# A change to a kernel

A Trainium2 kernel in raw Bass. Each change is traced through the code before it is run; then its result is given, and at the end why.

## The inputs

From the reference program:

~~~python
D_MODEL = 1024
BATCH = 1
SEQ = 512
DEPTH = 2
CHUNK = 64
D_MIX = D_MODEL
N_Q_HEADS = 8
N_KV_HEADS = 2
HEAD_DIM = 64
D_ATTN = N_Q_HEADS * HEAD_DIM
D_KV = N_KV_HEADS * HEAD_DIM
WINDOW = 128
WINDOW_CHUNKS = WINDOW // CHUNK
D_CONV = D_MIX // 4
CONV_WIDTH = 31
D_SC = D_MIX // 4
SC_WIDTH = 3
N_IN = D_ATTN + 2 * D_KV + 2 * D_CONV + 3 * D_SC
D_FF = 2816
RMS_EPS = 1e-6
LN_EPS = 1e-5
NEG_INF = -1e30
kernel_name = "hybrid_conformer_shortconv_swa_sink_encoder"
_drawn_inputs = setup_inputs
def setup_inputs(seed: int = 0) -> dict:
    key = jax.random.key(seed)
    ks = jax.random.split(key, 16)
    nrm = jax.random.normal
    f32 = jnp.float32
    x = nrm(ks[0], (BATCH, SEQ, D_MODEL), f32)
    g_norm = 1.0 + 0.02 * nrm(ks[1], (DEPTH, 3, D_MODEL), f32)
    w_ff_gate = nrm(ks[2], (DEPTH, 2, D_MODEL, D_FF), f32) * D_MODEL ** -0.5
    w_ff_up = nrm(ks[3], (DEPTH, 2, D_MODEL, D_FF), f32) * D_MODEL ** -0.5
    w_ff_down = nrm(ks[4], (DEPTH, 2, D_FF, D_MODEL), f32) * D_FF ** -0.5
    w_in = nrm(ks[5], (DEPTH, D_MODEL, N_IN), f32) * D_MODEL ** -0.5
    w_dw31 = nrm(ks[6], (DEPTH, CONV_WIDTH, D_CONV), f32) * CONV_WIDTH ** -0.5
    b_dw31 = 0.02 * nrm(ks[7], (DEPTH, D_CONV), f32)
    g_ln_conv = 1.0 + 0.02 * nrm(ks[8], (DEPTH, D_CONV), f32)
    b_ln_conv = 0.02 * nrm(ks[9], (DEPTH, D_CONV), f32)
    w_sc3 = nrm(ks[10], (DEPTH, SC_WIDTH, D_SC), f32) * SC_WIDTH ** -0.5
    sinks = 0.5 * nrm(ks[11], (DEPTH, N_Q_HEADS), f32)
    g_grp = 1.0 + 0.02 * nrm(ks[12], (DEPTH, D_MIX), f32)
    w_out = nrm(ks[13], (DEPTH, D_MIX, D_MODEL), f32) * D_MIX ** -0.5
    g_final = 1.0 + 0.02 * nrm(ks[14], (D_MODEL,), f32)
    return {"x": x, "g_norm": g_norm, "w_ff_gate": w_ff_gate, "w_ff_up": w_ff_up,
            "w_ff_down": w_ff_down, "w_in": w_in, "w_dw31": w_dw31, "b_dw31": b_dw31,
            "g_ln_conv": g_ln_conv, "b_ln_conv": b_ln_conv, "w_sc3": w_sc3, "sinks": sinks,
            "g_grp": g_grp, "w_out": w_out, "g_final": g_final}
def setup_inputs(seed=0):
    import zlib
    import numpy as np
    out = dict(_drawn_inputs(seed))
    spreads = {}
    factors = {'g_ln_conv': 4.74, 'b_ln_conv': 4.794, 'sinks': 8.0, 'g_grp': 2.827, 'g_final': 2.886}
    for name, (base, spread) in spreads.items():
        noise = np.random.default_rng([zlib.crc32(name.encode()), seed]).standard_normal(out[name].shape)
        drawn = base * np.exp(spread * noise) if base else spread * noise
        out[name] = __import__('jax').numpy.asarray(drawn.astype(out[name].dtype))
    for name, factor in factors.items():
        out[name] = (out[name] * factor).astype(out[name].dtype)
    return out
~~~

## The kernel

This version passes the check below. Parts that the changes do not touch are left out, as marked.

~~~python
from contextlib import ExitStack
import concourse.bass as bass
from concourse import mybir
F32 = mybir.dt.float32
F32R = mybir.dt.float32r
ALU = mybir.AluOpType
ACT = mybir.ActivationFunctionType
AX = mybir.AxisListType
P = 128
RMS_EPS = 1e-6
LN_EPS = 1e-5
CHUNK = 64
HEADS, KV_HEADS, HEAD_DIM = 8, 2, 64
RAW = 2
RING = 4
def encoder_trunk(nc, x_in, g_norm, w_gate, w_up, w_down, w_in, w_dw31, b_dw31, g_ln, b_ln, w_sc3,
                  sinks, g_grp, w_out, g_final, out):
    _, T, D = x_in.shape
    L, _, _, FF = w_gate.shape
    N_IN = w_in.shape[2]
    KD = D // P
    FT = FF // P
    HALF = FT // 2
    NT = T // P
    UT = N_IN // P
    TAPS = w_dw31.shape[1]
    SC_TAPS = w_sc3.shape[1]
    D_ATTN = HEADS * HEAD_DIM
    D_CONV = w_dw31.shape[2]
    CT = D_CONV // P
    assert (KD, NT, UT, CT) == (8, 4, 16, 2) and T == 512 and FT % 2 == 0 and D_ATTN == 4 * P
    CA, CG, UK, UV, UQ = [0, 2], [1, 3], 4, 5, 6
    SC, SX, SB = [10, 13], [11, 14], [12, 15]
    TWO_BANKS = 10
    COL = D_ATTN + 2 * KV_HEADS * HEAD_DIM
    COLS = ([COL, COL + 2 * P, COL + P, COL + 3 * P, D_ATTN, D_ATTN + P] + [None] * 4
            + [COL + (4 + i) * P for i in (2, 4, 0, 3, 5, 1)])
    GATE_UP, DOWN, W_IN, W_OUT = 0, 2 * FT, 2 * FT + 2 * KD, 2 * FT + 2 * KD + UT
    FFN = [0, W_OUT + KD]
    UNITS = FFN[1] + 2 * FT + 2 * KD
    PROJ = [0, 2 * FT, 2 * FT + UT]
    PROJS = PROJ[2] + 2 * FT
    RES = [0, KD, 2 * KD]
    RESES = 3 * KD
    NORM_FFN0, NORM_MIX, NORM_ATTN, NORM_FFN1 = range(4)
    NORMS = 4
    RSTDS = 3
# ... lines 48 to 55 stand in the diff
    C_GLN = C_BDW + L * CT
    C_BLN = C_GLN + L * CT
    C_SC3 = C_BLN + L * CT
    N_PAR = C_SC3 + L * SC_TAPS * CT
    N_DW = L * TAPS * CT
    assert N_PAR <= P and N_DW <= P and UNITS % RING == 0
    with ExitStack() as ctx:
        def sb(name, shape, dt=F32):
            return ctx.enter_context(nc.sbuf_tensor(name, shape, dt))
        def sem(name):
            return ctx.enter_context(nc.semaphore(name))
        x = sb("x", [P, KD, T])
        xh = sb("xh", [P, KD, T], F32R)
        xl = sb("xl", [P, KD, T], F32R)
# ... lines 70 to 72 left out
        sq = sb("sq", [P, 2, T])
        acc = sb("acc", [P, T])
        rstd = sb("rstd", [P, T])
# ... lines 76 to 78 left out
        par = sb("par", [P, N_PAR])
        dw = sb("dw", [P, N_DW])
# ... lines 81 to 110 left out
        xnat = at("xnat", [P, NT, D])
# ... lines 112 to 118 left out
        RES_BANK, STAT, SCORES, PROBS_T, HEADS_OUT = 4, 6, 2, 4, 7
        raw_landed = [sem(f"raw_landed{i}") for i in range(RAW)]
        in_landed = [sem(f"in_landed{i}") for i in range(NT)]
# ... lines 122 to 146 left out
        in_t = sem("in_t")
        sinks_ready = sem("sinks_ready")
        sig_ready = sem("sig_ready")
# ... lines 150 to 156 stand in the diff
        silu_conv = sem("silu_conv")
        sc_ready = sem("sc_ready")
        sqb_ready = sem("sqb_ready")
# ... lines 160 to 166 left out
        NORM_O = (stat_ready, root_ready, inv_ready, diag_ready, spread_ready, rstd, 0, HEADS_OUT)
# ... lines 168 to 187 left out
        block = ctx.enter_context(nc.Block())
        def apart(eng):
            eng.sem_inc(passed, 1)
# ... lines 191 to 194 left out
        out_attn_v = w_out[:, 0:D_ATTN, :].rearrange("l (h j p) c -> l h p j c", h=2, j=4)
        out_conv_v = w_out[:, D_ATTN:D, :].rearrange("l (g k p) c -> l g p k c", p=P, g=2)
        CONV_G, SC_G, ATTN_G = range(3)
        WO = [(SC_G, 0, 4), (ATTN_G, 0, 2), (ATTN_G, 2, 2), (ATTN_G, 4, 2), (CONV_G, 0, 4),
              (SC_G, 4, 4), (CONV_G, 4, 4), (ATTN_G, 6, 2)]
        UNITS_OF = [[i for i in range(KD) if WO[i][1] <= d < WO[i][1] + WO[i][2]] for d in range(KD)]
        COMPLETE = [[d for d in range(KD) if UNITS_OF[d][-1] == i] for i in range(KD)]
        GROUP_TILES = [[4, 5], [6, 7], [0, 1, 2, 3]]
# ... lines 203 to 208 stand in the diff
                for dst, src in parts:
                    sp.dma_start(dst, src).then_inc(raw_landed[s], 16)
            def ffn(l, j):
                with sp.Fori(0, FT) as f:
                    n = l * UNITS + FFN[j] + 2 * f
                    for s, v in enumerate((gate_v, up_v)):
                        load(n + s, s, [(raw[:, s, 0:KD, :], v[l, j, :, :, bass.ds(f * P, P)])])
                with sp.Fori(0, KD) as d:
                    n = l * UNITS + FFN[j] + DOWN + 2 * d
                    for s in range(2):
                        load(n + s, s, [(raw[:, s, :, :], down_v[l, j, s, :, :, bass.ds(d * P, P)])])
            with sp.Fori(0, L) as l:
                ffn(l, 0)
                for i in range(UT):
# ... lines 223 to 226 left out
                    else:
                        j = i - UQ
# ... lines 229 to 242 left out
            for t in range(NT):
                for h in range(2):
                    sp.wait_ge(y_read[h], t + 1)
                sp.dma_start(out[0, t * P:(t + 1) * P, :], ynat[:, t, :]).then_inc(out_landed, 16)
            sp.wait_ge(out_landed, 16 * NT)
# ... lines 248 to 257 left out
        def _(pool):
# ... lines 259 to 263 left out
            def sum_squares(read, first, count=KD):
                for i in range(count):
                    pool.wait_ge(sq_ready, first + i + 1)
# ... lines 267 to 271 left out
                    else:
                        pool.wait_ge(acc_ready, first + i)
# ... lines 274 to 276 left out
            with nc.gpsimd.Fori(0, L) as l:
                r, n = KD + l * RESES, l * NORMS
# ... lines 279 to 281 left out
                nc.gpsimd.memset(z[:, :, 0:TAPS - 1], 0.0)
                nc.gpsimd.memset(cx[:, :, 0:SC_TAPS - 1], 0.0)
                nc.gpsimd.memset(probs[:, :, 0:2, CHUNK:P], 0.0).then_inc(pads_zero, 1)
                for p in range(PAIRS):
# ... lines 286 to 288 left out
                    for j in range(1, 4):
                        if j > 1:
                            pool.wait_ge(sqa_sum, l * 3 * PAIRS + 3 * p + j - 1)
                        nc.gpsimd.tensor_tensor(to, sqa[:, 0] if j == 1 else to, sqa[:, j], ALU.add)\
                            .then_inc(sqa_sum, 1)
                sum_squares(n + NORM_MIX + 1, r + RES[1])
# ... lines 295 to 302 stand in the diff
                     (parnat[C_BDW:C_GLN, :], b_dw31.rearrange("l (c p) -> (l c) p", p=P)),
                     (parnat[C_GLN:C_BLN, :], g_ln.rearrange("l (c p) -> (l c) p", p=P)),
                     (parnat[C_BLN:C_SC3, :], b_ln.rearrange("l (c p) -> (l c) p", p=P)),
# ... lines 306 to 308 left out
            for l in range(L):
# ... lines 310 to 313 left out
                loads.append((parnat[c + 4:c + KD, :], grp[l, D_ATTN:D].rearrange("(k p) -> k p", p=P)))
            for dst, src in loads:
                act.dma_start(dst, src).then_inc(par_landed, 16)
            assert len(loads) == PAR_LOADS
            def split(l, n, tiles):
                n, s, landed = n
                act.wait_ge(raw_landed[s % 2], landed)
                act.wait_ge(unit_done, l * UNITS + n + 1)
                nc.scalar.copy(wh[:, s % RING, 0:tiles, :], raw[:, s % RAW, 0:tiles, :]).then_inc(hi_ready, 1)
            def unit(l, n):
                return n, n, l * PER_SLOT[n % 2] + 16 * (n // 2 + 1) + extra(n)
            def loop_unit(l, n0, i, k):
                return n0 + 4 * i + k, k, l * PER_SLOT[k % 2] + 16 * (n0 // 2 + k // 2 + 1) + extra(n0 + k) + 32 * i
            def scaled_x(count, d, column):
                cnt, first = count
                act.wait_ge(x_ready, cnt + 1)
                nc.scalar.activation(xh[:, d, :], x[:, d, :], ACT.Copy, scale=column).then_inc(xh_ready, 1)
# ... lines 331 to 337 left out
            def root(stream, n, features, eps=RMS_EPS):
                stat_s, root_s, _, _, _, _, k, b = stream
                act.wait_ge(stat_s, n + 1)
                nc.scalar.activation(small[:, k, 0, :], bank[b][:, 0:NT], ACT.Sqrt, bias=eps,
                                     scale=1.0 / features).then_inc(root_s, 1)
            def rsqrt_diagonal(stream, n):
                _, _, inv_s, diag_s, _, to, k, _ = stream
                act.wait_ge(inv_s, n + 1)
                for t in range(NT):
                    d = nc.scalar.activation(to[:, t * P:(t + 1) * P], ident[:, :], ACT.Copy,
                                             scale=small[:, k, 1, t:t + 1])
# ... lines 349 to 360 left out
            nc.scalar.copy(dw[:, :], bank[STAT][:, P:P + N_DW]).then_inc(const_ready, 1)
# ... lines 362 to 364 left out
            def ffn(l, j, last_tiles, last_ahead):
# ... lines 366 to 385 left out
                def residual(d, after):
# ... lines 387 to 391 left out
                    xd = x[:, bass.ds(d, 1), :].rearrange("p a t -> p (a t)")
                    xhd = xh[:, bass.ds(d, 1), :].rearrange("p a t -> p (a t)")
                    nc.scalar.activation(xhd, xd, ACT.Copy, scale=par[:, bass.ds(c, 1)]).then_inc(xh_ready, 1)
                    return s, xd
                with nc.scalar.Fori(0, KD // 2 - 1) as i:
                    for h in range(2):
                        s, xd = residual(2 * i + h, None)
                        squares((s, h, False), xd)
                        for k in range(2):
                            split(l, loop_unit(l, base + DOWN + 4, i, 2 * h + k), HALF)
                for h in range(2):
                    s, xd = residual(KD - 2 + h, None)
                    squares((s, h, False), xd)
                    for n in last_ahead[h]:
                        split(l, unit(l, n), last_tiles)
            with nc.scalar.Fori(0, L) as l:
                for n in range(4):
                    split(l, unit(l, n), KD)
# ... lines 410 to 425 stand in the diff
                    act.wait_ge(max_ready, l * PAIRS + p + 1)
                    if p:
                        act.wait_ge(probsT_ready, 2 * (l * PAIRS + p))
                    for kv in range(2):
                        for g in range(4):
                            keys = CHUNK if p == 0 and g < 2 else P
                            i = 4 * kv + g
                            nc.scalar.activation(probs[:, kv, g, 0:keys], bank[SCORES + kv][:, g * P:g * P + keys],
                                                 ACT.Exp, bias=soft[:, S_NEG, p, i:i + 1], scale=HEAD_DIM ** -0.5,
                                                 accum_out=soft[:, S_SUM, p, i:i + 1])
                    nc.scalar.activation(soft[:, S_ES, p, :], soft[:, S_SINK, p, :], ACT.Exp).then_inc(exp_ready, 1)
                def normalise(p):
                    act.wait_ge(den_ready, l * PAIRS + p + 1)
                    for i in range(8):
                        pr = probs[:, i // 4, i % 4, :]
                        t = nc.scalar.activation(pr, pr, ACT.Copy, scale=soft[:, S_R, p, i:i + 1])
                    t.then_inc(probs_ready, 1)
                def copy_probsT(p):
                    for kv in range(2):
                        act.wait_ge(probsT_ready, 2 * (l * PAIRS + p) + kv + 1)
                        if p:
                            act.wait_ge(o_ready, l * PAIRS + p)
                        nc.scalar.copy(probsT[:, kv, :, :].rearrange("p g q -> p (g q)"), bank[PROBS_T + kv][:, :])\
                            .then_inc(probsT_read, 1)
# ... lines 450 to 461 left out
                def root_b(norm, eps=RMS_EPS):
                    root(NORM_B, l * NORMS_B + norm, D_CONV, eps)
                def diagonal_b(norm):
                    rsqrt_diagonal(NORM_B, l * NORMS_B + norm)
                def read_heads(p):
                    act.wait_ge(o_ready, l * PAIRS + p + 1)
                    nc.scalar.copy(uq[:, 2 * p:2 * p + 2, :, :].rearrange("p c j q -> p (c j q)"),
                                   bank[HEADS_OUT][:, :]).then_inc(o_read, 1)
                    heads_squares(p)
                def high_y(tiles, y0, ready0):
                    for i, t in enumerate(tiles):
                        act.wait_ge(y_ready, l * KD + ready0 + i + 1)
                        nc.scalar.copy(chunked(yh[:, y0 + i, :], t), tile(t)).then_inc(yh_ready, 1)
                for b in range(2):
                    act.wait_ge(v_t, 2 * l + b + 1)
# ... lines 477 to 514 stand in the diff
                for c in range(CT):
                    act.wait_ge(ln_ready, l * 2 * CT + CT + c + 1)
                    apart(act)
                    nc.scalar.activation(u[:, CA[c], :], u[:, CA[c], :], ACT.Silu,
                                         bias=par[:, bass.ds(l * CT + C_BLN + c, 1)],
                                         scale=par[:, bass.ds(l * CT + C_GLN + c, 1)]).then_inc(silu_conv, 1)
                for c in range(CT):
                    act.wait_ge(silu_conv, l * CT + c + 1)
                    squares_b(NORM_CONV, c, u[:, CA[c], :])
                root_b(NORM_CONV)
                diagonal_b(NORM_CONV)
                high_y(CA, 4, Y_FIRST[CONV_G])
                for i in range(KD):
                    for d in COMPLETE[i]:
# ... lines 529 to 531 left out
                        nc.scalar.activation(xh[:, d, :], x[:, d, :], ACT.Copy,
                                             scale=par[:, bass.ds(l * 3 * KD + C_NORM + 2 * KD + d, 1)])\
# ... lines 534 to 542 left out
            for t in range(NT):
                act.wait_ge(y_t, 2 * t + 1)
                if t == 0:
                    act.wait_ge(inv_ready, L * NORMS + 1)
# ... lines 547 to 549 left out
        def _(dve):
            dve.sem_inc(lo_ready, RAW)
            dve.sem_inc(proj_read, 4)
            def split(l, n, s, tiles):
                dve.wait_ge(hi_ready, l * UNITS + n + 1)
                nc.vector.tensor_tensor(wl[:, s % RING, 0:tiles, :], raw[:, s % RAW, 0:tiles, :],
                                        wh[:, s % RING, 0:tiles, :].bitcast(F32), ALU.subtract)\
                    .then_inc(lo_ready, 1)
            def low_x(cnt, d, column):
# ... lines 559 to 561 left out
                nc.vector.scalar_tensor_tensor(out=ld, in0=xd, scalar=column, in1=hd.bitcast(F32),
                                               op0=ALU.mult, op1=ALU.subtract).then_inc(xl_ready, 1)
# ... lines 564 to 579 left out
            def ffn(l, j, last_tiles, last_ahead):
                base = FFN[j]
                def hidden(f, ahead):
# ... lines 583 to 587 left out
                    nc.vector.tensor_tensor(gate[:, :], bank[b][:, :], rstd[:, :], ALU.mult).then_inc(gate_ready, 1)
# ... lines 589 to 591 left out
                    nc.vector.tensor_tensor(prod[:, :], bank[b + 1][:, :], rstd[:, :], ALU.mult).then_inc(proj_read, 2)
# ... lines 593 to 596 left out
                    nc.vector.tensor_tensor(prod[:, :], gate[:, :], prod[:, :], ALU.mult).then_inc(prod_ready, 1)
# ... lines 598 to 610 left out
                def residual(d, h):
                    r = l * RESES + RES[2 * j] + d
                    dve.wait_ge(unit_done, l * UNITS + base + DOWN + 2 * d + RING + 2)
                    xd = x[:, bass.ds(d, 1), :].rearrange("p a t -> p (a t)")
                    nc.vector.scalar_tensor_tensor(out=xd, in0=bank[RES_BANK + h][:, :], scalar=0.5, in1=xd,
                                                   op0=ALU.mult, op1=ALU.add).then_inc(x_ready, 1)
                    low_x(KD + r, d, par[:, bass.ds(l * 3 * KD + C_NORM + (2 * j + 1) * KD + d, 1)])
                with nc.vector.Fori(0, KD // 2 - 1) as i:
                    for h in range(2):
                        residual(2 * i + h, h)
                        for k in range(2):
                            split(l, 4 * i + base + DOWN + 4 + 2 * h + k, 2 * h + k, HALF)
                for h in range(2):
# ... lines 624 to 630 stand in the diff
                ffn(l, 0, KD, [(W_IN, W_IN + 1), (W_IN + 2, W_IN + 3)])
                inverse(NORM_A, l * NORMS + NORM_MIX)
                dve.wait_ge(rstd_ready, l * RSTDS + 2)
# ... lines 634 to 639 left out
                def take(i):
                    dve.wait_ge(unit_done, l * UNITS + W_IN + i + 1 + RING)
                    b = i % 4 if i < TWO_BANKS else i % 2
                    if UQ <= i < UQ + 4:
                        nc.vector.tensor_tensor(uq[:, :, i - UQ, :], chunked(bank[b][:, :], i), chunked(rstd[:, :], i),
                                                ALU.mult).then_inc(proj_read, 1)
                    else:
                        nc.vector.tensor_tensor(u[:, i, :], bank[b][:, :], rstd[:, :], ALU.mult).then_inc(proj_read, 1)
                def taken(i):
                    dve.wait_ge(proj_read, l * PROJS + PROJ[1] + i + 1 + 4)
                def chunked(ap, t):
                    return ap.rearrange("p (n q) -> p n q", q=CHUNK) if UQ <= t < UQ + 4 else ap
# ... lines 652 to 673 stand in the diff
                        sc = bank[SCORES + kv][:, :].rearrange("p (g k) -> p g k", k=P)
                        if p == 0:
                            nc.vector.reduce_max(soft[:, S_MAX, p, 4 * kv:4 * kv + 2], sc[:, 0:2, 0:CHUNK], axis=AX.X)
# ... lines 677 to 680 left out
                    sk = sink[:, bass.ds(l * KV_HEADS * 4, KV_HEADS * 4)]
                    steps_done()
                    step(nc.vector.scalar_tensor_tensor(out=soft[:, S_M, p, :], in0=soft[:, S_MAX, p, :],
                                                        scalar=HEAD_DIM ** -0.5, in1=sk, op0=ALU.mult, op1=ALU.max))
                    steps_done()
                    nc.vector.tensor_scalar(soft[:, S_NEG, p, :], soft[:, S_M, p, :], -1.0, None, ALU.mult)
                    nc.vector.tensor_tensor(soft[:, S_SINK, p, :], sk, soft[:, S_M, p, :], ALU.subtract)\
                        .then_inc(max_ready, 1)
                def invert_sums(p):
                    dve.wait_ge(exp_ready, l * PAIRS + p + 1)
                    step(nc.vector.tensor_tensor(soft[:, S_DEN, p, :], soft[:, S_SUM, p, :], soft[:, S_ES, p, :],
                                                 ALU.add))
                    steps_done()
                    nc.vector.reciprocal(soft[:, S_R, p, :], soft[:, S_DEN, p, :]).then_inc(den_ready, 1)
                def scale_y(tiles, y0, stream, n):
                    dve.wait_ge(stream[4], n + 1)
                    apart(dve)
                    for i, t in enumerate(tiles):
                        nc.vector.scalar_tensor_tensor(out=tile(t), in0=tile(t),
                                                       scalar=par[:, bass.ds(l * KD + C_GRP + y0 + i, 1)],
                                                       in1=chunked(bank[stream[7]][:, :], t), op0=ALU.mult,
                                                       op1=ALU.mult).then_inc(y_ready, 1)
                def low_y(tiles, y0, ready0):
                    for i, t in enumerate(tiles):
                        dve.wait_ge(yh_ready, l * KD + ready0 + i + 1)
                        nc.vector.tensor_tensor(chunked(yl[:, y0 + i, :], t), tile(t),
                                                chunked(yh[:, y0 + i, :].bitcast(F32), t), ALU.subtract)\
                            .then_inc(yl_ready, 1)
                def short_conv(c):
                    a, b = SC[c], SB[c]
                    step(nc.vector.tensor_tensor(cx[:, c, SC_TAPS - 1:SC_TAPS - 1 + T], u[:, a, :], u[:, SX[c], :],
                                                 ALU.mult))
                    for t in range(SC_TAPS):
                        steps_done()
                        w = par[:, bass.ds(l * SC_TAPS * CT + C_SC3 + CT * t + c, 1)]
                        if t == 0:
                            step(nc.vector.tensor_scalar(u[:, a, :], cx[:, c, 0:T], w, None, ALU.mult))
                        else:
                            step(nc.vector.scalar_tensor_tensor(out=u[:, a, :], in0=cx[:, c, t:t + T], scalar=w,
                                                                in1=u[:, a, :], op0=ALU.mult, op1=ALU.add))
# ... lines 721 to 784 stand in the diff
                        .then_inc(ln_ready, 1)
                inverse(NORM_B, l * NORMS_B + NORM_CONV)
                scale_y(CA, 4, NORM_B, l * NORMS_B + NORM_CONV)
                low_y(CA, 4, Y_FIRST[CONV_G])
                assert own[0] == VEC_STEPS
                for i in range(KD):
                    if COMPLETE[i]:
                        dve.wait_ge(unit_done, l * UNITS + W_OUT + i + 1 + RING)
                        for d in COMPLETE[i]:
                            nc.vector.tensor_tensor(x[:, d, :], bank[d][:, :], x[:, d, :], ALU.add).then_inc(x_ready, 1)
                        for d in COMPLETE[i]:
                            low_x(KD + l * RESES + RES[1] + d, d,
                                  par[:, bass.ds(l * 3 * KD + C_NORM + 2 * KD + d, 1)])
                    split(l, W_OUT + 4 + i, i % 4, KD)
                ffn(l, 1, None, [(), ()])
            for d in range(KD):
                c = C_NORM + 3 * L * KD + d
                nc.vector.tensor_scalar(yT[:, d, :], x[:, d, :], par[:, c:c + 1], None, ALU.mult).then_inc(y_scaled, 1)
            inverse(NORM_A, L * NORMS)
            dve.wait_ge(inv_ready, L * NORMS + 1)
            for t in range(NT):
                dve.wait_ge(y_t, 2 * t + 2)
                nc.vector.tensor_scalar(ynat[:, t, T:2 * T], bank[2 * (t % 2) + 1][:, :], small[:, 0, 1, t:t + 1], None,
                                        ALU.mult).then_inc(y_read[1], 1)
        @block.tensor
        def _(pe):
            pe.sem_inc(unit_done, RING)
# ... lines 812 to 815 left out
            for d in range(KD):
                if d >= 2:
                    pe.wait_ge(x_ready, d - 1)
                for t in range(NT):
                    if d == 0:
                        pe.wait_ge(in_landed[t], 16)
                    mm = nc.tensor.transpose(bank[RES_BANK + d % 2][:, t * P:(t + 1) * P],
                                             xnat[:, t, d * P:(d + 1) * P], ident[:, :])
                mm.then_inc(in_t, 1)
            def tile_product(o, s, k, ah, al, first, last):
# ... lines 826 to 837 stand in the diff
                    for i, tile in enumerate(tiles):
                        mm = nc.tensor.matmul(bank[stream[7]][:, t:t + 1], tile[:, t * P:(t + 1) * P], ones[:, 0:1],
                                              start=i == 0, stop=i == len(tiles) - 1)
# ... lines 841 to 844 left out
            def spread(stream, n):
                _, _, _, diag_s, spread_s, src, _, b = stream
                pe.wait_ge(diag_s, n + 1)
                nc.tensor.matmul(bank[b][:, :], ones[:, :], src[:, :], start=True, stop=True).then_inc(spread_s, 1)
            def project_pair(l, n, q, h, done, between):
                for k in range(2):
                    projection(l, n + k, 2 * h + k, 2 * h + k, l * PROJS + q + k + 1, done)
                    if k == 0:
                        between()
            def pair(l, n, q, h, done):
                for k in range(2):
                    projection(l, n + k, 2 * h + k, 2 * h + k, l * PROJS + q + k + 1, done)
            def ffn(l, j):
                base, q0 = FFN[j], PROJ[2 * j]
                done = l * RESES + (0, 2 * KD)[j]
                project_pair(l, base, q0, 0, done, lambda: stat(done + KD))
                spread(NORM_A, l * NORMS + (NORM_FFN0, NORM_FFN1)[j])
                pair(l, base + 2, q0 + 2, 1, done)
                with nc.tensor.Fori(1, FT // 2) as i:
                    for h in range(2):
                        pair(l, 4 * i + base + 2 * h, 4 * i + q0 + 2 * h, h, done)
# ... lines 866 to 877 left out
                                                  f == 0, f == FT - 1)
                            mm.then_inc(unit_done, 1)
# ... lines 880 to 888 stand in the diff
                def spread_b(norm):
                    spread(NORM_B, l * NORMS_B + norm)
                def scores(p):
                    if p:
                        pe.wait_ge(exp_ready, l * PAIRS + p)
                    for kv in range(2):
                        rows = slice(64 * kv, 64 * kv + 64)
                        for c in range(2):
                            n = 2 * p + c
                            k0 = max(0, (n - 1) * CHUNK)
                            keys = (n + 1) * CHUNK - k0
                            for pr in range(2):
                                g = (2 * c + pr) * P
                                mm = nc.tensor.matmul(
                                    bank[SCORES + kv][:, g:g + keys],
                                    uq[rows, n, 2 * pr:2 * pr + 2, :].rearrange("p j q -> p (j q)"),
                                    u[rows, UK, k0:k0 + keys], start=True, stop=True)
                    mm.then_inc(scores_ready, 1)
                def transpose_probs(p):
                    pe.wait_ge(probs_ready, l * PAIRS + p + 1)
                    if p:
                        pe.wait_ge(probsT_read, 2 * (l * PAIRS + p))
                    else:
                        pe.wait_ge(v_ready, 2 * l + 2)
                    for kv in range(2):
                        for g in range(4):
                            mm = nc.tensor.transpose(bank[PROBS_T + kv][:, g * P:(g + 1) * P], probs[:, kv, g, :],
                                                     ident[:, :])
                        mm.then_inc(probsT_ready, 1)
                def heads(p):
                    if p:
                        pe.wait_ge(o_read, l * PAIRS + p)
                    for kv in range(2):
                        pe.wait_ge(probsT_read, 2 * (l * PAIRS + p) + kv + 1)
                        apart(pe)
                        for c in range(2):
                            n = 2 * p + c
                            K = CHUNK if n == 0 else P
                            mm = nc.tensor.matmul(bank[HEADS_OUT][64 * kv:64 * kv + 64, c * 256:(c + 1) * 256],
                                                  vtok[0:K, n, 64 * kv:64 * kv + 64],
                                                  probsT[0:K, kv, 2 * c:2 * c + 2, :], start=True, stop=True)
                    mm.then_inc(o_ready, 1)
                def project_y(i, between={}):
                    g, d0, n = WO[i]
                    tiles = GROUP_TILES[g]
                    pe.wait_ge(lo_ready, l * UNITS + W_OUT + i + 1 + RAW)
                    for dd in range(n):
                        for k, y in enumerate(tiles):
                            pe.wait_ge(yl_ready, l * KD + Y_FIRST[g] + k + 1)
                            mm = tile_product(bank[d0 + dd][:, :], i % RING, k * n + dd, yh[:, y, :], yl[:, y, :],
                                              i == UNITS_OF[d0 + dd][0] and k == 0,
                                              i == UNITS_OF[d0 + dd][-1] and k == len(tiles) - 1)
                        if dd in between:
                            between[dd]()
                    mm.then_inc(unit_done, 1)
                take_in(0)
                stat(done + KD)
                take_in(1)
                spread(NORM_A, l * NORMS + NORM_MIX)
                for i in range(2, 11):
                    take_in(i)
                pe.wait_ge(proj_read, l * PROJS + PROJ[1] + 10 + 4)
                for b in range(2):
                    for i in range(4):
                        t0 = max(0, (4 * b + i - 1) * CHUNK)
                        mm = nc.tensor.transpose(bank[PROBS_T + b][:, i * P:(i + 1) * P], u[:, UV, t0:t0 + P],
                                                 ident[:, :])
# ... lines 956 to 985 stand in the diff
                                              stop=c == CT - 1)
                    mm.then_inc(mean_ready, 1)
                def stat_ln():
                    pe.wait_ge(ln_ready, l * 2 * CT + CT)
                    stat_b(NORM_LN)
                def stat_conv():
                    pe.wait_ge(ln_ready, (l + 1) * 2 * CT)
# ... lines 993 to 1003 stand in the diff
            def tokens(t):
                for h in range(2):
# ... lines 1006 to 1013 left out
            pe.wait_ge(acc_ready, L * RESES + KD)
            sum_features(NORM_A, [acc])
# ... lines 1016 to 1022 stand in the diff
def kernel(**inputs):
    import numpy as _np
# ... lines 1025 to 1038 left out
~~~

## The check

Each version is built for the chip and then run in the instruction-level simulator with its race detector on. The run must end, and the outputs must be finite and agree with the reference within bounds. A version can fail by a data race, a semaphore race, a deadlock, NaN or inf, wrong values, a read of memory that it has not written, or a refusal by the build. The simulator fills memory that was never written with NaN and refuses most reads of bytes that still belong to an earlier tile. The race detector takes semaphore waits and drains, with what follows from them, as order. Queue order serves between TensorE's matmuls and transposes, except in the row-tile case below; on another engine it does not order a compute instruction's write after an earlier compute instruction's read, whatever the distance. It also counts as data races, when nothing orders them, two engines on one PSUM bank and 32-partition quadrant, reads included; two matmuls from different row tiles of one tiling mode into one bank and quadrant; and two Pool instructions in which different Q7 cores both read or both write the same 16 partitions, the cores being counted from each operand's start partition. A wait on an engine's compute instruction covers its earlier compute instructions. Most reads of SBUF or PSUM bytes last written under another tensor's name are refused, padding included.

## Change 1, to the kernel above

~~~diff
--- before.py
+++ after.py
@@ -48,8 +48,9 @@
     NORM_SC, NORM_LN, NORM_CONV = range(3)
     NORMS_B = 3
     PAIRS = T // (2 * CHUNK)
-    TAP_BLOCKS = [2, 3, 2, 3, 2, 3, 2, 2, 1, 2, 1, 1, 2, 1, 3]
-    assert sum(TAP_BLOCKS) == TAPS - 1
+    TAP_BLOCKS = [(0, 4, 0), (0, 4, 0)] + [(n, 0, 0) for n in (2, 3, 2, 3, 2, 3, 1, 1, 1, 2, 1, 1)] \
+        + [(0, 0, n) for n in (2, 4, 2)]
+    assert all(sum(b[0] + b[1 + c] for b in TAP_BLOCKS) == TAPS - 1 for c in range(CT))
     C_NORM = 0
     C_GRP = C_NORM + 3 * L * KD + KD
     C_BDW = C_GRP + L * KD
@@ -150,7 +151,7 @@
         pads_zero = sem("pads_zero")
         gated = sem("gated")
         first_tap = sem("first_tap")
-        conv_step = sem("conv_step")
+        conv_step = [sem(f"conv_step{c}") for c in range(CT)]
         vec_step = sem("vec_step")
         mean_ready = sem("mean_ready")
         ln_ready = sem("ln_ready")
@@ -203,6 +204,8 @@
         Y_FIRST = [6, 0, 2]
         @block.sync
         def _(sp):
+            for t in range(NT):
+                sp.dma_start(xnat[:, t, :], x_in[0, t * P:(t + 1) * P, :]).then_inc(in_landed[t], 16)
             def load(n, s, parts):
                 sp.wait_ge(lo_ready, n + 1)
                 apart(sp)
@@ -295,8 +298,6 @@
                 sum_squares(n + NORM_FFN1 + 1, r + RES[2])
         @block.scalar
         def _(act):
-            for t in range(NT):
-                act.dma_start(xnat[:, t, :], x_in[0, t * P:(t + 1) * P, :]).then_inc(in_landed[t], 16)
             grp = g_grp
             loads = [(parnat[C_NORM:C_NORM + 3 * L * KD, :], g_norm.rearrange("l i (k p) -> (l i k) p", p=P)),
                      (parnat[C_NORM + 3 * L * KD:C_GRP, :], g_final.rearrange("(k p) -> k p", p=P)),
@@ -410,16 +411,15 @@
                 ffn(l, 0, KD, [(W_IN, W_IN + 1), (W_IN + 2, W_IN + 3)])
                 rsqrt(l * NORMS + NORM_MIX)
                 for m in range(CT):
-                    for k in range(2):
-                        split(l, unit(l, W_IN + 4 + 2 * m + k), KD)
+                    split(l, unit(l, W_IN + 4 + 2 * m), KD)
                     act.wait_ge(proj_read, l * PROJS + PROJ[1] + 2 * m + 2 + 4)
                     nc.scalar.activation(u[:, CG[m], :], u[:, CG[m], :], ACT.Sigmoid).then_inc(sig_ready, 1)
-                for c in range(CT):
-                    act.wait_ge(gated, l * CT + c + 1)
+                    split(l, unit(l, W_IN + 5 + 2 * m), KD)
+                    act.wait_ge(gated, l * CT + m + 1)
                     apart(act)
-                    nc.scalar.activation(u[:, CA[c], :], z[:, c, 0:T], ACT.Identity,
-                                         scale=dw[:, bass.ds(l * TAPS * CT + c, 1)],
-                                         bias=par[:, bass.ds(l * CT + C_BDW + c, 1)]).then_inc(first_tap, 1)
+                    nc.scalar.activation(u[:, CA[m], :], z[:, m, 0:T], ACT.Identity,
+                                         scale=dw[:, bass.ds(l * TAPS * CT + m, 1)],
+                                         bias=par[:, bass.ds(l * CT + C_BDW + m, 1)]).then_inc(first_tap, 1)
                 for i in range(4, 11):
                     split(l, unit(l, W_IN + 4 + i), KD)
                 def exps(p):
@@ -477,38 +477,38 @@
                     nc.scalar.copy(vtok[:, 4 * b:4 * b + 4, :].rearrange("p n d -> p (n d)"), bank[PROBS_T + b][:, :])\
                         .then_inc(v_ready, 1)
                 exps(0)
+                normalise(0)
                 split(l, unit(l, W_IN + 15), KD)
-                normalise(0)
                 copy_probsT(0)
+                exps(1)
+                normalise(1)
                 split(l, unit(l, W_OUT + 0), KD)
-                exps(1)
+                read_heads(0)
                 split(l, unit(l, W_OUT + 1), KD)
-                normalise(1)
-                read_heads(0)
-                split(l, unit(l, W_OUT + 2), KD)
                 copy_probsT(1)
                 exps(2)
                 normalise(2)
-                split(l, unit(l, W_OUT + 3), KD)
+                split(l, unit(l, W_OUT + 2), KD)
                 read_heads(1)
                 copy_probsT(2)
+                exps(3)
+                normalise(3)
+                split(l, unit(l, W_OUT + 3), KD)
+                read_heads(2)
+                copy_probsT(3)
                 for c in range(CT):
                     act.wait_ge(sc_ready, l * CT + c + 1)
                     squares_b(NORM_SC, c, u[:, SB[c], :])
-                exps(3)
-                read_heads(2)
-                normalise(3)
                 root_b(NORM_SC)
                 diagonal_b(NORM_SC)
-                copy_probsT(3)
                 read_heads(3)
-                high_y(SB, 6, Y_FIRST[SC_G])
                 root(NORM_O, l * NORMS + NORM_ATTN, D_ATTN)
                 rsqrt_diagonal(NORM_O, l * NORMS + NORM_ATTN)
+                high_y(SB, 6, Y_FIRST[SC_G])
+                high_y([UQ + i for i in range(2)], 0, Y_FIRST[ATTN_G])
                 for c in range(CT):
                     act.wait_ge(ln_ready, l * 2 * CT + c + 1)
                     squares_b(NORM_LN, c, u[:, CA[c], :])
-                high_y([UQ + i for i in range(2)], 0, Y_FIRST[ATTN_G])
                 root_b(NORM_LN, LN_EPS)
                 high_y([UQ + i for i in range(2, 4)], 2, Y_FIRST[ATTN_G] + 2)
                 diagonal_b(NORM_LN)
@@ -624,7 +624,6 @@
                     residual(KD - 2 + h, h)
                     for n in last_ahead[h]:
                         split(l, n, n, last_tiles)
-            CONV_STEPS = CT * (TAPS - 1)
             with nc.vector.Fori(0, L) as l:
                 for n in range(4):
                     split(l, n, n, KD)
@@ -652,22 +651,19 @@
                 def tile(t):
                     return uq[:, :, t - UQ, :] if UQ <= t < UQ + 4 else u[:, t, :]
                 def taps(block):
-                    first = 1 + sum(TAP_BLOCKS[:block])
-                    count = TAP_BLOCKS[block]
+                    both, *one = TAP_BLOCKS[block]
+                    first = [1 + sum(b[0] + b[1 + c] for b in TAP_BLOCKS[:block]) for c in range(CT)]
+                    tiles = [c for c in range(CT) if both or one[c]]
+                    count = both or max(one)
                     def tap(c, t):
                         nc.vector.scalar_tensor_tensor(
                             out=u[:, CA[c], :], in0=z[:, c, bass.ds(t, T)],
                             scalar=dw[:, bass.ds(l * TAPS * CT + CT * t + c, 1)],
-                            in1=u[:, CA[c], :], op0=ALU.mult, op1=ALU.add).then_inc(conv_step, 1)
-                    if block == 0:
-                        for c in range(CT):
-                            dve.wait_ge(first_tap, l * CT + c + 1)
-                            tap(c, first)
-                        first, count = first + 1, count - 1
+                            in1=u[:, CA[c], :], op0=ALU.mult, op1=ALU.add).then_inc(conv_step[c], 1)
                     with nc.vector.Fori(0, count) as t:
-                        for c in range(CT):
-                            dve.wait_ge(conv_step, l * CONV_STEPS + CT * t + CT * (first - 2) + c + 1)
-                            tap(c, t + first)
+                        for c in tiles:
+                            dve.wait_ge(conv_step[c], l * TAPS + t + first[c])
+                            tap(c, t + first[c])
                 def maxima(p):
                     dve.wait_ge(scores_ready, l * PAIRS + p + 1)
                     for kv in range(2):
@@ -721,64 +717,80 @@
                     steps_done()
                     nc.vector.tensor_tensor(u[:, b, :], u[:, b, :], u[:, a, :], ALU.mult)\
                         .then_inc(sc_ready, 1)
-                for m in range(CT):
-                    for k in range(2):
-                        take(2 * m + k)
-                    for k in range(2):
-                        split(l, W_IN + 4 + 2 * m + k, 2 * m + k, KD)
+                def gated_input(m):
                     dve.wait_ge(sig_ready, l * CT + m + 1)
                     if m == 0:
                         dve.wait_ge(pads_zero, l + 1)
                     nc.vector.tensor_tensor(z[:, m, TAPS - 1:TAPS - 1 + T], u[:, CA[m], :], u[:, CG[m], :], ALU.mult)\
                         .then_inc(gated, 1)
+                def first_tap_there(c):
+                    dve.wait_ge(first_tap, l * CT + c + 1)
+                    dve.sem_inc(conv_step[c], 1)
+                take(0)
+                split(l, W_IN + 4, 0, KD)
+                take(1)
+                gated_input(0)
+                split(l, W_IN + 5, 1, KD)
+                first_tap_there(0)
+                taps(0)
+                take(2)
+                split(l, W_IN + 6, 2, KD)
+                taps(1)
+                take(3)
+                gated_input(1)
+                split(l, W_IN + 7, 3, KD)
+                first_tap_there(1)
                 for i in range(4, 10):
                     take(i)
                     split(l, W_IN + 4 + i, i % 4, KD)
-                    taps(i - 4)
+                    taps(i - 2)
                 take(10)
+                maxima(0)
                 split(l, W_IN + 14, 2, KD)
-                maxima(0)
-                taps(6)
+                taps(8)
+                invert_sums(0)
                 take(11)
+                taps(9)
                 split(l, W_IN + 15, 3, KD)
-                invert_sums(0)
-                taps(7)
+                taps(10)
+                maxima(1)
                 take(12)
-                taps(8)
-                maxima(1)
+                invert_sums(1)
                 split(l, W_OUT + 0, 0, KD)
-                taps(9)
+                taps(11)
                 take(13)
-                invert_sums(1)
                 split(l, W_OUT + 1, 1, KD)
+                maxima(2)
                 taken(12)
                 short_conv(0)
-                taps(10)
+                invert_sums(2)
                 take(14)
-                maxima(2)
                 split(l, W_OUT + 2, 2, KD)
-                taps(11)
-                invert_sums(2)
+                taps(12)
+                maxima(3)
                 take(15)
+                taps(13)
+                invert_sums(3)
                 taken(15)
                 short_conv(1)
                 split(l, W_OUT + 3, 3, KD)
-                maxima(3)
-                taps(12)
-                invert_sums(3)
                 inverse(NORM_B, l * NORMS_B + NORM_SC)
-                taps(13)
+                taps(14)
                 scale_y(SB, 6, NORM_B, l * NORMS_B + NORM_SC)
                 low_y(SB, 6, Y_FIRST[SC_G])
-                taps(14)
                 inverse(NORM_O, l * NORMS + NORM_ATTN)
+                taps(15)
+                taps(16)
+                scale_y([UQ, UQ + 1], 0, NORM_O, l * NORMS + NORM_ATTN)
+                low_y([UQ], 0, Y_FIRST[ATTN_G])
                 dve.wait_ge(mean_ready, l + 1)
                 for c in range(CT):
                     nc.vector.scalar_tensor_tensor(out=u[:, CA[c], :], in0=bank[STAT][:, :], scalar=-1.0 / D_CONV,
                                                    in1=u[:, CA[c], :], op0=ALU.mult, op1=ALU.add).then_inc(ln_ready, 1)
-                scale_y([UQ + i for i in range(4)], 0, NORM_O, l * NORMS + NORM_ATTN)
+                scale_y([UQ + 2, UQ + 3], 2, NORM_O, l * NORMS + NORM_ATTN)
+                low_y([UQ + 1], 1, Y_FIRST[ATTN_G] + 1)
                 inverse(NORM_B, l * NORMS_B + NORM_LN)
-                low_y([UQ + i for i in range(4)], 0, Y_FIRST[ATTN_G])
+                low_y([UQ + 2, UQ + 3], 2, Y_FIRST[ATTN_G] + 2)
                 dve.wait_ge(spreadb_ready, l * NORMS_B + NORM_LN + 1)
                 for c in range(CT):
                     nc.vector.tensor_tensor(u[:, CA[c], :], u[:, CA[c], :], bank[STAT][:, :], ALU.mult)\
@@ -826,12 +838,15 @@
                 nc.tensor.matmul(o, wh[:, s, k, :], ah, start=first, stop=False)
                 nc.tensor.matmul(o, wh[:, s, k, :], al, start=False, stop=False)
                 return nc.tensor.matmul(o, wl[:, s, k, :], ah, start=False, stop=last)
-            def projection(l, n, s, b, reads, done):
+            def projection(l, n, s, b, reads, done, halfway=()):
                 pe.wait_ge(lo_ready, l * UNITS + n + 1 + RAW)
                 pe.wait_ge(proj_read, reads)
                 for k in range(KD):
                     pe.wait_ge(xl_ready, done + k + 1)
                     mm = tile_product(bank[b][:, :], s, k, xh[:, k, :], xl[:, k, :], k == 0, k == KD - 1)
+                    if k == KD // 2 - 1:
+                        for small_step in halfway:
+                            small_step()
                 mm.then_inc(unit_done, 1)
             def sum_features(stream, tiles):
                 for t in range(NT):
@@ -880,9 +895,9 @@
             with nc.tensor.Fori(0, L) as l:
                 ffn(l, 0)
                 done = l * RESES + KD
-                def take_in(i):
+                def take_in(i, halfway=()):
                     projection(l, W_IN + i, i % 4, i % 4 if i < TWO_BANKS else i % 2,
-                               l * PROJS + PROJ[1] + i + 1 + (0 if i < TWO_BANKS else 2), done)
+                               l * PROJS + PROJ[1] + i + 1 + (0 if i < TWO_BANKS else 2), done, halfway)
                 def stat_b(norm):
                     pe.wait_ge(sqb_ready, (l * NORMS_B + norm + 1) * CT)
                     sum_features(NORM_B, [sq[:, c, :] for c in range(CT)])
@@ -956,30 +971,27 @@
                     mm.then_inc(v_t, 1)
                 scores(0)
                 take_in(11)
-                take_in(12)
-                transpose_probs(0)
-                scores(1)
+                take_in(12, [lambda: transpose_probs(0), lambda: scores(1)])
+                heads(0)
                 take_in(13)
-                heads(0)
-                take_in(14)
                 transpose_probs(1)
                 scores(2)
-                take_in(15)
+                take_in(14)
                 heads(1)
-                transpose_probs(2)
-                scores(3)
+                take_in(15, [lambda: transpose_probs(2), lambda: scores(3)])
                 heads(2)
+                transpose_probs(3)
                 pe.wait_ge(rstd_ready, l * RSTDS + 2)
                 stat_b(NORM_SC)
-                transpose_probs(3)
+                heads(3)
                 spread_b(NORM_SC)
-                heads(3)
                 def stat_attn():
                     pe.wait_ge(sqa_sum, (l + 1) * 3 * PAIRS)
                     pe.wait_ge(o_read, (l + 1) * PAIRS)
                     sum_features(NORM_O, [prod])
                 def mean():
-                    pe.wait_ge(conv_step, (l + 1) * CONV_STEPS_ALL)
+                    for c in range(CT):
+                        pe.wait_ge(conv_step[c], (l + 1) * TAPS)
                     pe.wait_ge(y_ready, l * KD + Y_FIRST[SC_G] + CT)
                     for c in range(CT):
                         mm = nc.tensor.matmul(bank[STAT][:, :], ones[:, :], u[:, CA[c], :], start=c == 0,
@@ -993,11 +1005,12 @@
                     stat_b(NORM_CONV)
                 pe.wait_ge(proj_read, l * PROJS + PROJ[2] + 4)
                 pe.wait_ge(exp_ready, (l + 1) * PAIRS)
-                project_y(0, {0: stat_attn, 1: mean, 2: lambda: spread(NORM_O, l * NORMS + NORM_ATTN)})
-                stat_ln()
-                project_y(1, {0: lambda: spread_b(NORM_LN)})
-                project_y(2, {1: stat_conv})
-                project_y(3, {0: lambda: spread_b(NORM_CONV)})
+                stat_attn()
+                project_y(0, {0: lambda: spread(NORM_O, l * NORMS + NORM_ATTN), 3: mean})
+                project_y(1, {0: stat_ln})
+                project_y(2, {0: lambda: spread_b(NORM_LN)})
+                project_y(3, {1: stat_conv})
+                spread_b(NORM_CONV)
                 for i in range(4, KD):
                     project_y(i)
                 ffn(l, 1)
@@ -1016,7 +1029,6 @@
             for t in range(1, NT):
                 tokens(t)
 PAR_LOADS = 14
-CONV_STEPS_ALL = 2 * 30
 VEC_STEPS = 3 * 4 + 2 * 4
 _INS = ["x", "g_norm", "w_ff_gate", "w_ff_up", "w_ff_down", "w_in", "w_dw31", "b_dw31",
         "g_ln_conv", "b_ln_conv", "w_sc3", "sinks", "g_grp", "w_out", "g_final"]
~~~

### Trace

1. The diff in order.
 - `TAP_BLOCKS` becomes 17 triples (both, tile 0 only, tile 1 only).
 - `conv_step` becomes one semaphore per tile.
 - The `xnat` loads move from the ACT queue to the SP queue, with the same `in_landed[t]`.
 - ACT interleaves its splits, sigmoids and first taps per tile `m`.
 - The ACT order of `exps`, `normalise`, `copy_probsT`, `read_heads`, the norm roots and `high_y` changes.
 - DVE `CONV_STEPS` goes. `taps` indexes per tile. `gated_input` and `first_tap_there` are new. The DVE order changes, and `scale_y` and `low_y` for the attention group are split.
 - PE `projection` gains `halfway` steps. The order of heads, scores and transposes changes (banks 2, 3, 4, 5, 7), as does the order around `project_y`. `mean` waits on both `conv_step[c]`.
 - `CONV_STEPS_ALL` goes.

2. Do the tap counts add up? Tile 0 takes 4+4, then 2+3+2+3+2+3+1+1+1+2+1+1 = 22, which is 30. Tile 1 takes 22 and then 2+4+2 = 8, also 30. DVE calls `taps(0)`, `taps(1)`, `taps(2..7)` from `taps(i - 2)` with i = 4..9, then 8 to 16, so each block runs once.

3. Semaphore values for `conv_step[c]`: `dve.sem_inc(conv_step[c], 1)` plus 30 taps gives 31 = TAPS per layer. The wait is `l * TAPS + t + first[c]`.
 - Tile 0, layer 0: block 0 has first = 1, so its first trip waits for 1, which `first_tap_there(0)` supplies.
 - Block 2 has first = [9, 1], so its first trip waits for 9 and 1.
 - The last tap has index 30 and waits for 30, that is, the increment plus 29 taps.
 - Layer 1 starts at 31 and its first tap waits for 32. The sequencer increment there comes after DVE's wait on `mean_ready` of layer 0, which PE gives only after both semaphores reach 31.

 Only one set of increments can meet each wait.

4. First-tap data. ACT waits `gated` for tile m before it overwrites `u[:, CA[m], :]`, and DVE waits `first_tap` before its taps. Because `first_tap` follows `gated`, it also orders the reads of `z` after the write. The sigmoid's wait, `PROJ[1] + 2 * m + 2 + 4`, covers takes 0 and 1 for m = 0. ACT does split W_IN+4, sigmoid, split W_IN+5, then waits `gated`; DVE does split W_IN+4, take 1, `gated_input(0)`, split W_IN+5. Nothing crosses there, and m = 1 has the same shape.

5. The `xnat` loads on SP: PE still waits `in_landed[t]` to 16 before transposing, and each semaphore has one DMA. The place of `xnat` is in left-out lines, but SP could already load `raw` beside it before the change.

6. Do the `halfway` steps disturb the open accumulation? `take_in(12)` uses bank 0, `transpose_probs(0)` banks 4 and 5, `scores(1)` banks 2 and 3. The Trainium skill's PSUM page says `first_mm` clears only the bank holding the output, so bank 0 keeps its partial sum. `take_in(15)` is in bank 1, with the same result.

7. Progress of the attention chain, layer 0.
 - Pair 0: `scores(0)` follows takes 0..9. DVE does `take(10)`, `maxima(0)`, split 14, `invert_sums(0)`; ACT does `exps(0)`, `normalise(0)`, split 15. PE's `transpose_probs(0)` in `take_in(12)` waits `probs_ready` 1, reachable without `take(12)`.
 - Pair 1: `maxima(1)` precedes `take(12)` on DVE. `scores(1)` is issued at half of `take_in(12)`, so it is met. ACT's `exps(1)` needs `probsT_ready` 2, which is there.
 - Pair 2: `scores(2)` follows `take_in(13)`. `invert_sums(2)` needs `exps(2)`, which ACT reaches after split W_OUT+1 and `copy_probsT(1)`.
 - Pair 3: `scores(3)` lies in `take_in(15)`, which needs `take(13)` and `probs_ready` 3, both earlier on DVE's path. `heads(2)` needs `read_heads(1)`, and `transpose_probs(3)` needs `normalise(3)`.

 All of these proceed.

8. Around NORM_SC. PE does `transpose_probs(3)`, `stat_b(NORM_SC)`, `heads(3)`, `spread_b(NORM_SC)`. ACT does `copy_probsT(3)`, the SC squares, `root_b`, `diagonal_b`, `read_heads(3)`. DVE does `short_conv(1)`, split W_OUT+3, `inverse(NORM_B, ... NORM_SC)`, `taps(14)`, `scale_y(SB, ...)`. `heads(3)` needs `o_read` 3 from `read_heads(2)`, already issued, and `probsT_read` 8. This part completes, so `scale_y(SB)` runs and raises `y_ready` to 2.

9. What follows on ACT? After the diff:
 `root(NORM_O, l * NORMS + NORM_ATTN, D_ATTN)`
 `rsqrt_diagonal(NORM_O, l * NORMS + NORM_ATTN)`
 `high_y(SB, 6, Y_FIRST[SC_G])`
 The old order had `high_y(SB, ...)` first. On DVE the order is `scale_y(SB, ...)`, `low_y(SB, 6, Y_FIRST[SC_G])`, `inverse(NORM_O, ...)`. Can both queues advance?
 - `root(NORM_O)` waits for `stat_ready`. PE runs `stat_attn()` after `spread_b(NORM_SC)` and its waits on `proj_read` and `exp_ready`, which are met. `stat_attn` needs four `o_read`s and Pool's sums of the head squares, whose work ACT has issued by then. So the root can run.
 - `rsqrt_diagonal` opens with `act.wait_ge(inv_s, n + 1)`. NORM_O's third entry is `inv_ready` and NORM_ATTN = 2, so in layer 0 the wait is for 3. FFN0 and MIX supply 1 and 2; the third is DVE's `inverse(NORM_O, ...)`. The body of `inverse` is left out, but the printed stream has no other call for it in this phase.
 - DVE reaches that call only past `low_y(SB, 6, Y_FIRST[SC_G])`, whose wait is `dve.wait_ge(yh_ready, l * KD + ready0 + i + 1)`. `Y_FIRST[SC_G]` = 0, so in layer 0 this is `yh_ready >= 1`.
 - `yh_ready` is raised only by `high_y`, and the first `high_y` on ACT is the one for SB, behind `rsqrt_diagonal(NORM_O)`.

 ACT waits for DVE's `inverse`, DVE waits for ACT's `high_y`. The waits stand in in-order instruction streams, so neither is passed. No other engine raises `inv_ready` or `yh_ready` in the printed lines.

10. Could PE break the cycle? It does `project_y(0)`, whose matmuls wait `yl_ready` for the SC group; that comes from `low_y`, itself blocked. PE stops too, then Pool and SP behind it. The cycle does not depend on timing.

11. The remaining places, briefly. `low_y([UQ])` comes after `scale_y([UQ, UQ + 1])`, which waits for spread O, issued in `project_y(0)` after dd = 0; `mean` at dd = 3 needs taps 15 and 16, which DVE issues before that scale. The split Y indices 2, 3, 4, 5 match `Y_FIRST[ATTN_G]` = 2. Nothing there comes before the stop in step 9.

12. Weighing. The tap counters, banks and attention chain close. The certain fault is the ACT/DVE cycle in the first layer: `rsqrt_diagonal(NORM_O)` ahead of `high_y(SB)` on ACT, against `low_y(SB)` ahead of `inverse(NORM_O)` on DVE. It occurs on every schedule, and no earlier race was found in the printed lines. The forecast is that the run will stop without ending.

Verdict before the run: it deadlocks (chance of passing: 3 in 100).

### Result

The version deadlocked.

~~~text
DeadlockException: Deadlock detected!
simulate(): machine quiescent with 16 timeline(s) still parked — deadlock:
  Core 0: DVE waits for ACT, ACT waits for DVE.
  The program has branches, so an instruction said to be still to come may never run.
  Core 0: DVE is stuck at I-3525 (TensorTensor, kernel.py:702): yh_ready (Sem151) is 0 and must be >= 1. ACT I-1542 (TensorCopy, kernel.py:474) would add 1, but comes 5 instructions after I-1533, where ACT is stuck; 7 more instructions would add t
~~~

## Trying a fix

Step 9 found it: DVE I-3525 is `low_y(SB)`, ACT I-1533 `rsqrt_diagonal(NORM_O)`, I-1542 `high_y(SB)`; the message is cut. The same slip follows: `project_y(1)` needs `yl_ready` 6 before `stat_ln`, but ACT's `root_b(NORM_LN)`, awaiting `stat_ln`, blocks the last `high_y`.

~~~diff
--- before.py
+++ after.py
@@ -503,7 +503,7 @@
                 diagonal_b(NORM_SC)
                 read_heads(3)
+                high_y(SB, 6, Y_FIRST[SC_G])
                 root(NORM_O, l * NORMS + NORM_ATTN, D_ATTN)
                 rsqrt_diagonal(NORM_O, l * NORMS + NORM_ATTN)
-                high_y(SB, 6, Y_FIRST[SC_G])
                 high_y([UQ + i for i in range(2)], 0, Y_FIRST[ATTN_G])
                 for c in range(CT):
@@ -1008,5 +1008,6 @@
                 stat_attn()
                 project_y(0, {0: lambda: spread(NORM_O, l * NORMS + NORM_ATTN), 3: mean})
-                project_y(1, {0: stat_ln})
+                stat_ln()
+                project_y(1)
                 project_y(2, {0: lambda: spread_b(NORM_LN)})
                 project_y(3, {1: stat_conv})
~~~

`high_y(SB)` needs only `scale_y(SB)`, so `low_y(SB)` and then `inverse(NORM_O)` proceed. `stat_ln` before `project_y(1)` needs only the mean subtraction and two squares, so `root_b(NORM_LN)` frees the last attention tiles. Its bank 6 was read before `ln_ready` rose, and no count changes. The remaining risk is a race in parts the first run never reached, or in left-out lines; a pass is likely. Chance of passing: 86 in 100.

The patched version passed the check.

The run confirms that with both reorderings the version ends with agreeing outputs; it was not run on a chip. Neither hunk was tested alone, so the second cycle rests on the printed waits; the line that raises the statistic's semaphore after `sum_features` is not printed. The patch cures the fault, giving up the placement of `stat_ln` inside `project_y(1)`. To keep it, the last attention tiles could instead move ahead of `root_b(NORM_LN)` on ACT and `inverse` for NORM_LN on DVE.

## Why change 1 failed

Each engine's stream passes its waits in order, so engines whose signals lead from one to the next and back must place those steps in compatible order; this comes from the code. The first cycle joins ACT and DVE, and the second also runs through PE. Before the change, ACT ran `high_y(SB, ...)` ahead of NORM_O's root and diagonal, and PE called `stat_ln()` ahead of `project_y(1, ...)`. The Trainium skill's page on debugging hangs lists unsatisfiable semaphore waits as a cause of hangs, so a chip would hang too.

The trace in hindsight. The forecast was right, and step 9 decided it: the message confirms the `yh_ready` wait and the ACT/DVE pair.

One step has a false detail. Step 7 says `probs_ready` 3 is "earlier on DVE's path"; ACT's `normalise(2)` raises it, and DVE only supplies `invert_sums(2)` before it. The tap sums (30 and 30), the 31 per layer and `inv_ready` 3 recount correctly.

Step 11 looked at the split attention tiles but missed the second cycle: `yl_ready` reaches 4 where `project_y(1, ...)` needs 5, then 6, ahead of `stat_ln`. Step 5 rested on left-out lines, as did the body of `inverse` in step 9; the result settles the latter's place in the cycle.

To carry over. When producer or consumer steps are reordered on any engine, list each engine's waits in order, follow each wait to the step that raises it, over as many engines as the chain crosses, and recount the waits that must pass before a callback inside a product loop is reached.
